# A change to a kernel

A Trainium2 kernel in raw Bass. Each change is traced through the code before it is run; then its result is given, and at the end why.

## The inputs

From the reference program:

~~~python
D_MODEL = 1024
BATCH = 1
SEQ = 512
DEPTH = 2
CTX_LEN = 256
GRID_W = 64
N_MIXERS = 4
N_GQA = (DEPTH + 3) // N_MIXERS
N_S5 = (DEPTH + 2) // N_MIXERS
N_SSD = (DEPTH + 1) // N_MIXERS
N_NA = DEPTH // N_MIXERS
N_MOD = 6
D_FF = 4 * D_MODEL
NORM_EPS = 1e-6
GQA_HEAD_DIM = 128
GQA_HEADS = D_MODEL // GQA_HEAD_DIM
GQA_KV_HEADS = 2
GQA_GROUP = GQA_HEADS // GQA_KV_HEADS
Q_BLOCK = 128
ROPE_THETA = 10000.0
S5_GROUP = 16
S5_GROUPS = D_MODEL // S5_GROUP
S5_STATE = 64
S5_DT_MIN = 0.001
S5_DT_MAX = 0.1
SSD_D_INNER = 2 * D_MODEL
SSD_HEAD_DIM = 64
SSD_HEADS = SSD_D_INNER // SSD_HEAD_DIM
SSD_GROUPS = 4
SSD_STATE = 128
SSD_CONV = 5
SSD_CHUNK = 128
SSD_CONV_CH = SSD_D_INNER + 2 * SSD_GROUPS * SSD_STATE
SSD_IN = SSD_D_INNER + SSD_CONV_CH + 2 * SSD_HEADS
SSD_DT_MIN = 0.001
SSD_DT_MAX = 0.1
NA_HEAD_DIM = 64
NA_HEADS = D_MODEL // NA_HEAD_DIM
NA_WIN_ROWS = 8
NA_WIN_COLS = 16
kernel_name = "hybrid_interleaved_flow_trunk"
~~~

The reference program's inputs, by name, type and shape:

~~~text
x: float32 [1, 512, 1024]
c: float32 [1, 1024]
ctx: float32 [1, 256, 1024]
c_ctx: float32 [1024]
ada_w: float32 [2, 1024, 6144]
ada_b: float32 [2, 6144]
norm_g: float32 [2, 4, 1024]
mlp_w1: float32 [2, 1024, 4096]
mlp_w2: float32 [2, 4096, 1024]
gqa_w_qkv: float32 [1, 1024, 1536]
gqa_q_norm: float32 [1, 128]
gqa_k_norm: float32 [1, 128]
gqa_w_o: float32 [1, 1024, 1024]
s5_a_re: float32 [1, 2, 64, 64]
s5_a_im: float32 [1, 2, 64, 64]
s5_log_dt: float32 [1, 2, 64]
s5_b_re: float32 [1, 2, 64, 64, 16]
s5_b_im: float32 [1, 2, 64, 64, 16]
s5_c_re: float32 [1, 2, 64, 16, 64]
s5_c_im: float32 [1, 2, 64, 16, 64]
s5_d: float32 [1, 1024]
s5_glu_w: float32 [1, 1024, 1024]
s5_glu_b: float32 [1, 1024]
ssd_w_in: float32 [0, 1024, 5184]
ssd_conv_w: float32 [0, 5, 3072]
ssd_conv_b: float32 [0, 3072]
ssd_dt_bias: float32 [0, 2, 32]
ssd_a_log: float32 [0, 2, 32]
ssd_d: float32 [0, 32]
ssd_norm_g: float32 [0, 2048]
ssd_w_out: float32 [0, 2048, 1024]
na_w_qkv: float32 [0, 1024, 3072]
na_rpb: float32 [0, 16, 15, 31]
na_w_o: float32 [0, 1024, 1024]
~~~

## The kernel

This version passes the check below. Parts that the changes do not touch are left out, as marked.

~~~python
import math
from contextlib import ExitStack
import numpy as np
import concourse.bass as bass
from concourse import mybir
F32 = mybir.dt.float32
F32R = mybir.dt.float32r
ACT = mybir.ActivationFunctionType
ALU = mybir.AluOpType
AX = mybir.AxisListType
P = 128
D = 1024
KT = D // P
SEQ, CTX = 512, 256
T = CTX + SEQ
CH = 8
NCC, NCL = CTX // CH, SEQ // CH
NCH = NCC + NCL
FF = 4 * D
EPS = 1e-6
HD = 128
HEADS, KVH = 8, 2
GROUPS, SC = 64, 16
NP = 64
UNIT = 2048
# ... lines 26 to 31 stand in the diff
PI_LO = TWO_PI - PI_HI - PI_MID
def build(nc, a, out):
    ctx = ExitStack()
    with ctx:
        sems = {}
        def sem(name):
            if name not in sems:
                sems[name] = ctx.enter_context(nc.semaphore(name))
            return sems[name]
        def sb(stack, name, shape, dt=F32):
            return stack.enter_context(nc.sbuf_tensor(name, shape, dt))
        ps = ctx.enter_context(nc.psum_tensor("ps", [P, 8, 512], F32))
        xT = sb(ctx, "xT", [P, KT, T])
        sq = sb(ctx, "sq", [P, 2, T])
        tmp = sb(ctx, "tmp", [P, 2, T])
        rst = sb(ctx, "rst", [P, T])
        consts = sb(ctx, "squares_rot", [P, 3 * P])
        ident, ones, rotm = consts[:, 0:P], consts[:, P:2 * P], consts[:, 2 * P:3 * P]
        cmask = sb(ctx, "cmask", [P, SC])
        dcol = sb(ctx, "dcol", [P, SC])
# ... lines 52 to 79 left out
        with ExitStack() as s:
            ytok = sb(s, "ytok", [P, CH, D])
            pv = sb(s, "pv", [P, 2 * GROUPS * SC + SC])
            qv = sb(s, "qv", [P, 2 * GROUPS, SC])
            powT = sb(s, "powT", [P, 2, 9, P])
            a8 = sb(s, "a8", [P, 2, 2, 2, 32])
            S = sb(s, "S", [P, 97 * P])
            with ExitStack() as s1:
                U = sb(s1, "U", [P, GROUPS, NCH])
                pw = sb(s1, "pw", [P, 2 * GROUPS, SC])
                qw = sb(s1, "qw", [P, 2 * GROUPS, SC])
                wp = sb(s1, "wp", [P, 8, P])
                wT = sb(s1, "wT", [P, 8, P])
                kf = sb(s1, "kf", [P, 2, 15 * SC])
                ml = sb(s1, "ml", [P, 8, CH, SC])
# ... lines 95 to 101 stand in the diff
        h1 = S[:, 0:KT * T].rearrange("p (k t c) -> p k t c", k=KT, t=CH)
        units = []
        def square_units(w, n0, n):
            v = w.rearrange("(k p) n -> p k n", p=P)
            return [(True, v[:, :, n0 + 256 * i:n0 + 256 * (i + 1)]) for i in range(n)]
        def ada_units(l, j0, j1):
            v = a["ada_w"][l].rearrange("(k p) n -> p k n", p=P)
            return [(False, v[:, :, 256 * i:256 * (i + 1)]) for i in range(4 * j0, 4 * j1)]
        first = ada_units(0, 0, 2) + square_units(a["gqa_w_qkv"][0], 0, 6) + ada_units(0, 2, 6) \
# ... lines 111 to 130 left out
        def groups_after(m):
            for l, m0, g0 in ((1, M_MLP1, G_MLP1), (0, M_MLP0, G_MLP0)):
                if m0 <= m < m0 + 2 * NG:
                    c = m - m0
                    if c == 2 * NG - 1:
                        return g0 + 10 * NG
                    return g0 + 2 + 10 * (c // 2) - (8 if c % 2 else 0) if c else g0 + 2
# ... lines 138 to 169 left out
        def mul_buf(t):
            return t[:, :, :].rearrange("p a b -> p (a b)")[:, 0:1024].rearrange("p (g t c) -> p g t c", g=8, t=CH)
        def per_t(t, b, d):
            g0 = d * GROUPS + 8 * b
            return t[:, g0:g0 + 8, :].unsqueeze(2).to_broadcast([P, 8, CH, SC])
        def power(r, b, d, inward):
            g0 = d * GROUPS + 8 * b
            lo = 0 if inward else 1
            v = powT[:, r, lo:lo + 8, g0:g0 + 8]
# ... lines 179 to 184 stand in the diff
            if is_b:
                v = S[:, 2048:2048 + 3072].rearrange("p (r s c) -> p r s c", r=3, s=NP)
                return v[:, lo:lo + 2, :, c].rearrange("p r s -> p (r s)")
            return S[:, C3 + 192 * c + NP * lo:C3 + 192 * c + NP * lo + P]
        att = [(hd, q0, nk) for hd in range(HEADS) for q0, nk in ((0, 2), (CTX, 6), (CTX + 256, 6))]
        def wide_units(u):
            return sum(nk == 6 for _, _, nk in att[:u])
        def tile64(i):
# ... lines 193 to 198 stand in the diff
            def x_rows(t, is_ctx):
                src = a["ctx" if is_ctx else "x"][0].rearrange("(j t) n -> t j n", t=CH)[t]
                nch = NCC if is_ctx else NCL
                per = P // nch
                tile = t // per + (0 if is_ctx else 2)
                return tile, xtok[nch * (t % per):nch * (t % per + 1), tile, :], src
            def load(n, src, k):
                sp.dma_start(slot_view(n, k), src).then_inc(sem(f"raw_landed{n % NRAW}"), 16)
            kinds = [s for s, _ in first]
            for is_ctx in (True, False):
                for t in range(CH):
                    tile, dst, src = x_rows(t, is_ctx)
                    sp.dma_start(dst, src).then_inc(sem(f"x_landed{tile}"), 16)
            for n, (is_split, src) in enumerate(first):
# ... lines 213 to 218 left out
                load(n, src, 8)
# ... lines 220 to 244 left out
            with sp.Fori(1, 6) as i:
                mlp0_double(i, True)
            n = base + 48
            mm = m + 24
            tail = [(w1v[0][13], 8), (w2v[0][12], 2), (w1v[0][14], 8), (w2v[0][13], 2),
                    (w1v[0][15], 8), (w2v[0][14], 2), (w2v[0][15], 2)]
            for c, (src, k) in enumerate(tail):
                if c < 4:
                    if c % 2:
                        sp.wait_ge(sem("ada_used"), 24 + 24 - 2 + c // 2 + 1)
                    else:
                        sp.wait_ge(sem("w_split"), mm - 2 + c // 2 + 1)
                else:
                    sp.wait_ge(sem("w_split"), mm + c - 4 + 1)
                load(n + c, src, k)
            assert n + 7 == N_GLU and mm + 7 == M_GLU
            sp.wait_ge(sem("x_added"), 2 * KT)
            for r, name in enumerate(("s5_b_re", "s5_b_im")):
                sp.dma_start(S[:, 1024 * r:1024 * (r + 1)],
                             a[name][0].rearrange("d g p c -> (d g) (p c)")).then_inc(sem("s5_in"), 16)
            for r, name in enumerate(("s5_c_re", "s5_c_im")):
                sp.dma_start(S[:, 6144 + 1024 * r:6144 + 1024 * (r + 1)],
# ... lines 267 to 271 left out
            with nc.allow_non_contiguous_dma(reason="1 KiB and 4 KiB of parameters"):
                sp.dma_start(dtl, a["s5_log_dt"][0].rearrange("d (g o) -> (d g) o", o=1)) \
                    .then_inc(sem("s5_in"), 16)
                dsrc = a["s5_d"][0].rearrange("(b s c) -> s c b", s=4, c=SC)
                for s in range(4):
                    sp.dma_start(dcol[32 * s:32 * s + SC, :], dsrc[s]).then_inc(sem("d_in"), 16)
            sp.wait_ge(sem("yT_ready"), KT)
            for c, (_, src) in enumerate(glu):
                load(N_GLU + c, src, 8)
# ... lines 281 to 286 left out
            with sp.Fori(0, LOOPS) as i:
                mlp1_double(i)
            for c, (src, k) in enumerate(((w1v[1][15], 8), (w2v[1][14], 2), (w2v[1][15], 2))):
                free_split(M_MLP1 + 29 + c - 4)
                load(N_MLP1 + 29 + c, src, k)
            ov = out[0].rearrange("(j t) n -> t j n", t=CH)
# ... lines 293 to 297 left out
            sp.wait_ge(sem("stored"), 16 * CH)
        @block.gpsimd
        def _(pool):
# ... lines 301 to 304 left out
            nc.gpsimd.memset(dcol[:, :], 0.0).then_inc(sem("d_zero"), 1)
            zero_y(KT)
            pool.wait_ge(sem("prep_over"), 1)
            pool.wait_ge(sem("h1_ready"), KT)
            for b in range(8):
                for d in range(2):
                    i = 2 * b + d
                    if i >= 1:
# ... lines 313 to 324 stand in the diff
            mm = nc.tensor.matmul
            def split_matmul(o, l_hi, l_lo, r_hi, r_lo, chunks, first_, last_):
                q = None
                for i, (lw, rw) in enumerate(((l_hi, r_hi), (l_hi, r_lo), (l_lo, r_hi))):
                    for c, (t0, n) in enumerate(chunks):
                        q = mm(o[:, c, :], lw, rw[:, t0:t0 + n], start=first_ and i == 0,
                               stop=last_ and i == 2)
                return q
# ... lines 333 to 335 left out
            def tiles(m, g0, k_tiles, width, moving, chunks, gi=0, wi=0, static=True, between=None):
# ... lines 337 to 340 left out
                for j in range(width // P):
                    g = g0 + j
# ... lines 343 to 353 left out
            def ada(n, col, ni=0):
                pe.wait_ge(sem(f"raw_landed{n % NRAW}"), 16 * (n // NRAW + 1) + ni)
                w = slot_view(n, 8)
                for j in range(2):
                    for k in range(KT):
                        q = mm(ps[:, 7, bass.ds(col + 2 * j, 2)], w[:, k, P * j:P * j + P], sil[:, :, k],
                               start=k == 0, stop=k == KT - 1)
                q.then_inc(sem("ada_used"), 1)
            def norm_sum(n):
                for k in range(KT):
                    pe.wait_ge(sem("sq_ready"), KT * n + k + 1)
                    for c, (t0, w) in enumerate(norm_chunks(n)):
                        q = mm(ps[:, c, 0:w], ones, sq[:, k % 2, t0:t0 + w], start=k == 0, stop=k == KT - 1)
# ... lines 367 to 369 left out
            nc.tensor.transpose(ps[:, 6, 0:90], rows[0:90, 0, :], ident[0:90, 0:90])
            nc.tensor.transpose(ps[:, 6, 128:224], rows[0:96, 1, :], ident[0:96, 0:96]).then_inc(sem("cols_ready"), 1)
            for r in range(6):
                pe.wait_ge(sem(f"x_landed{r}"), 16 * (4 if r < 2 else 2))
                for half in range(2):
# ... lines 375 to 377 left out
                    for k in range(4):
                        q = nc.tensor.transpose(ps[:, e % 6, P * k:P * k + P],
                                                xtok[:, r, P * (4 * half + k):P * (4 * half + k) + P], ident)
# ... lines 381 to 405 left out
            for hd in range(HEADS + KVH + 1):
                if hd < HEADS + KVH:
# ... lines 408 to 410 left out
                    for c, (t0, w) in enumerate(L0):
                        q = mm(ps[:, 2 * (hd % 2) + c, 0:w], ones, sq[:, hd % 2, t0:t0 + w], start=True, stop=True)
# ... lines 413 to 423 left out
            def scores(t):
                hd, q0, nk = att[t // 2]
# ... lines 426 to 430 left out
                for c, (t0, w) in enumerate(chunks):
                    q = mm(ps[:, 2 * (t % 2) + c, 0:w], lhs, key[:, t0:t0 + w], start=True, stop=True)
# ... lines 433 to 435 left out
            for u, (hd, q0, nk) in enumerate(att):
# ... lines 437 to 439 left out
                for t in (2 * u, 2 * u + 1):
# ... lines 441 to 445 left out
                    for kt in range(nk):
                        o = 256 * (kt % 2) + P * (t % 2)
                        q = nc.tensor.transpose(ps[:, 4 + kt // 2, o:o + P], sq[:, t % 2, P * kt:P * kt + P], ident)
# ... lines 449 to 454 left out
                for kt in range(nk):
                    q = mm(ps[:, 7, 0:256], vt[:, kt, HD * (hd // 4):HD * (hd // 4) + HD],
# ... lines 457 to 464 left out
            def mlp(l, m0, g0, n0, chunks):
# ... lines 466 to 472 left out
                def double(i, with_ada, static=False):
                    for st in range(2):
                        c = 2 * st
                        z_unit(m0 + 1 + c, g0 + 2 + 10 * st, static, 20 * i, 4 * i)
                        adas = [lambda o=o: ada(n0 + 2 + 4 * st + 2 * o, MODC + 4 * (c + o) + 16 * i, 32 * i)
                                for o in range(2)] if with_ada else None
                        y_unit(st, m0 + 2 + c, g0 + 4 + 10 * st, 4 * i, static, 20 * i, 4 * i, adas)
                z_unit(m0, g0)
                with pe.Fori(0, 6) as i:
                    double(i, l == 0)
                double(6, False, True)
                z_unit(m0 + 29, g0 + 142)
                y_unit(14, m0 + 30, g0 + 144)
                y_unit(15, m0 + 31, g0 + 152)
# ... lines 487 to 491 left out
            def turn(i, srcs, name="turned"):
                if i >= 4:
                    pe.wait_ge(sem("turn_taken"), i - 3)
                for c, (src, p, w) in enumerate(srcs):
                    q = nc.tensor.transpose(ps[0:w, i % 4, P * c:P * c + p], src, ident[0:p, 0:p])
# ... lines 497 to 504 left out
            for v, (lo, is_b) in enumerate(((1, True), (0, True), (0, False), (1, False))):
                for c0 in range(0, SC, 4):
                    turn(i, [(bc_src(lo, is_b, c), P, P) for c in range(c0, c0 + 4)])
                    i += 1
            pe.wait_ge(sem("turn_taken"), i)
            pe.wait_ge(sem("h1_ready"), KT)
            for t in range(CH):
                for half in range(2):
                    turn(i, [(h1[:, 4 * half + k, t, :], P, NCH) for k in range(4)])
                    i += 1
            pe.wait_ge(sem("turn_taken"), i)
            for b in range(16):
                if i >= 4:
                    pe.wait_ge(sem("turn_taken"), i - 3)
                for c in range(4):
                    q = nc.tensor.transpose(ps[:, i % 4, NCH * c:NCH * c + NCH],
                                            htok[0:NCH, 4 * b + c, :, :].rearrange("p t c -> p (t c)"),
                                            ident[0:NCH, 0:NCH])
# ... lines 523 to 553 stand in the diff
                    if i2 >= 2:
                        pe.wait_ge(sem("ml_taken"), i2 - 1)
                    for t in range(4):
                        tt = 4 * (h % 2) + t
                        q = nc.tensor.transpose(ps[:, 5 + h % 2, P * t:P * t + P],
                                                kf[:, h // 2, SC * (7 - tt):SC * (7 - tt) + P], ident)
                    q.then_inc(sem("ml_ready"), 1)
                pe.wait_ge(sem("ml_taken"), 4 * b + 4)
                for hf in range(2):
                    i2 = 2 * b + hf
                    if i2 >= 1:
                        pe.wait_ge(sem("yl_taken"), i2)
                    for g in range(4):
# ... lines 567 to 575 stand in the diff
                        pe.wait_ge(sem("ys_taken"), i2 - 3)
# ... lines 577 to 583 stand in the diff
                if k >= 4:
                    pe.wait_ge(sem("g_ready"), k - 3)
                for t in range(CH):
                    q = nc.tensor.transpose(ps[:, 4 + k % 4, NCL * t:NCL * t + NCL], ytok[0:NCL, t, P * k:P * k + P],
                                            ident[0:NCL, 0:NCL])
                q.then_inc(sem("yT_ready"), 1)
            pe.wait_ge(sem("h_split"), 3 * KT)
            for u in range(4):
                tiles(M_GLU + u, G_GLU + 2 * u, KT, 256, h_tile, L1)
# ... lines 593 to 600 left out
            for r in range(4):
                for half in range(2):
                    for k in range(4):
                        q = nc.tensor.transpose(ps[:, 2 * r + half, P * k:P * k + P],
                                                xT[:, 4 * half + k, CTX + P * r:CTX + P * r + P], ident)
                    q.then_inc(sem("oT_ready"), 1)
        @block.scalar
        def _(act):
            A_ = nc.scalar.activation
            act.dma_start(consts[:, :], a["consts"][:, 0:3 * P]).then_inc(sem("const_in"), 16)
            act.dma_start(cmask[:, :], a["consts"][:, 3 * P:3 * P + SC]).then_inc(sem("const_in"), 16)
            act.dma_start(rope[:, 0:2 * SEQ], a["consts"][:, 3 * P + SC:]).then_inc(sem("rope_in"), 16)
            for r0, src in ((0, a["c"][0]), (8, a["c_ctx"]), (16, a["norm_g"]), (80, a["s5_glu_b"]),
                            (88, a["gqa_q_norm"]), (89, a["gqa_k_norm"])):
                names = " ".join("abc"[:len(src.shape)])
                flat = src.rearrange(f"{names} -> ({names})") if len(src.shape) > 1 else src
# ... lines 617 to 620 left out
            def split_hi(m, n, mi=0, ni=0):
# ... lines 622 to 624 left out
                A_(w_hi[:, m % 2, :], raw[:, n % NRAW, :], ACT.Copy).then_inc(sem("w_hi_done"), 1)
            def norm_rstd(n, src_ready):
                ch = norm_chunks(n)
                w = sum(c[1] for c in ch)
                for k in range(KT):
# ... lines 630 to 632 left out
                    A_(sq[:, k % 2, 0:w], norm_src(n, k), ACT.Square).then_inc(sem("sq_ready"), 1)
                act.wait_ge(sem("sq_used"), KT * (n + 1))
                A_(by_chunk(rst[:, 0:w], ch), banks(0, ch), ACT.Ln, bias=epsc[:, :], scale=1.0 / D) \
                    .then_inc(sem("rln_done"), 1)
                act.wait_ge(sem("rln_done"), n + 1)
                A_(rst[:, 0:w], rst[:, 0:w], ACT.Exp, scale=-0.5).then_inc(sem("rstd_ready"), 1)
            def h_heads(base, w):
                for k in range(KT):
                    act.wait_ge(sem("h_full"), base + k + 1)
                    A_(h_hi[:, k, 0:w], tmp[:, k % 2, 0:w], ACT.Copy).then_inc(sem("h_hi_done"), 1)
            for r in range(6):
                if r == 0:
                    act.wait_ge(sem("cols_taken"), 1)
                    A_(sil[:, :, :].rearrange("p v k -> p (v k)"), cols[:, 0:16], ACT.Silu).then_inc(sem("sil_ready"), 1)
                act.wait_ge(sem("xT_ready"), 2 * r + 1)
                A_(xT[:, 0:4, P * r:P * r + P], ps[:, (2 * r) % 6, :].rearrange("p (k t) -> p k t", k=4), ACT.Copy) \
# ... lines 649 to 659 left out
            def head_square(hd):
# ... lines 661 to 663 left out
                A_(sq[:, hd % 2, :], qk[:, hd, :], ACT.Square).then_inc(sem("hsq_ready"), 1)
            act.wait_ge(sem("sq_used"), KT)
            head_square(0)
            for hd in range(HEADS + KVH):
# ... lines 668 to 672 left out
                A_(by_chunk(tmp[:, hd % 2, :], L0), banks(2 * (hd % 2), L0), ACT.Ln, bias=epsc[:, :], scale=1.0 / HD) \
                    .then_inc(sem("hln_done"), 1)
                act.wait_ge(sem("hln_done"), hd + 1)
                A_(tmp[:, hd % 2, :], tmp[:, hd % 2, :], ACT.Exp, scale=-0.5).then_inc(sem("hrstd_ready"), 1)
            act.wait_ge(sem("acc_taken"), 10)
            split_hi(6, 8 + 6 + 16)
            def softmax_exp(t):
# ... lines 680 to 684 left out
                A_(by_chunk(sq[:, t % 2, 0:P * nk], ch), banks(2 * (t % 2), ch), ACT.Exp,
# ... lines 686 to 688 left out
            for u, (hd, q0, nk) in enumerate(att):
# ... lines 690 to 692 left out
                for b in ((0, 2) if nk == 6 else (0,)):
                    q = A_(pT[:, u % 2, 2 * b:2 * b + 2, :], ps[:, 4 + b, :].rearrange("p (k t) -> p k t", k=2), ACT.Copy)
# ... lines 695 to 699 left out
                A_(h_hi[:, hd, q0:q0 + 256], ps[:, 7, 0:256], ACT.Copy) \
# ... lines 701 to 705 left out
            def y_there(g0):
                def f(k):
                    act.wait_ge(sem("acc_taken"), g0 + k + 1)
# ... lines 709 to 716 left out
            def mlp(l, m0, g0, n0, chunks, period):
                w = sum(c[1] for c in chunks)
                def z_tile(j, group, g, gi=0, zi=0, wi=0, static=True):
# ... lines 720 to 723 left out
                    A_(by_chunk(sq[:, j, 0:w], chunks), ring(g, chunks), ACT.Relu).then_inc(sem("relu_done"), 1)
# ... lines 725 to 727 left out
                    A_(a_hi[:, 2 * (group % 2) + j, 0:w], tmp[:, j, 0:w], ACT.Copy).then_inc(sem("a_hi_done"), 1)
# ... lines 729 to 734 left out
                z_unit(0, g0)
                def double(i, rel, static, last=False):
                    for st in range(2):
                        c = 2 * st
                        split_hi(m0 + 2 + c, nn(c + 1, i, 0), 4 * i, 16 * (period // 4) * i)
                        z_unit(2 * rel + st + 1, g0 + 2 + 10 * st + (20 * rel), 20 * (i - rel), 0, 4 * (i - rel), static)
# ... lines 741 to 745 left out
                with act.Fori(1, 6 if period == 8 else 7) as i:
                    double(i, 1, False)
                if period == 8:
                    n = n0 + 49
                    for st in range(2):
                        split_hi(m0 + 26 + 2 * st, n + 1 + 2 * st)
                        z_unit(13 + st, g0 + 122 + 10 * st)
# ... lines 753 to 757 left out
                z_unit(15, g0 + 142)
                split_hi(m0 + 31, n + 2)
            mlp(0, M_MLP0, G_MLP0, N_MLP0, L0, 8)
            norm_rstd(3, y_there(G_GLU - 8))
            norm_rstd(4, x_updated(KT))
            act.wait_ge(sem("s5_in"), 16 * 7)
            A_(dtc, dtl, ACT.Exp).then_inc(sem("dt_ready"), 1)
            act.wait_ge(sem("lam_dt"), 1)
            A_(mag, lr, ACT.Exp).then_inc(sem("mag_ready"), 1)
            act.wait_ge(sem("angles"), 1)
            A_(sn, ang, ACT.Sin)
# ... lines 769 to 792 stand in the diff
                act.wait_ge(sem("g_ready"), k + 1)
                A_(h_hi[:, k, 0:SEQ], ybuf[:, k, 0:SEQ], ACT.Copy).then_inc(sem("h_hi_done"), 1)
            for u in range(4):
                split_hi(M_GLU + u, N_GLU + u) if u == 0 else None
                if u + 1 < 4:
                    split_hi(M_GLU + u + 1, N_GLU + u + 1)
                else:
                    split_hi(M_MLP1, N_MLP1)
                for j in range(2):
# ... lines 802 to 805 left out
                    A_(sq[:, j, 0:SEQ], ring(g, L1)[:, 0, :], ACT.Sigmoid, bias=cols[:, 80 + 2 * u + j:81 + 2 * u + j]) \
# ... lines 807 to 813 left out
            for r in range(4):
                act.wait_ge(sem("oT_ready"), 2 * r + 1)
                A_(xtok[:, r, 0:512], ps[:, 2 * r, :], ACT.Copy).then_inc(sem("o_act"), 1)
        @block.vector
        def _(dve):
# ... lines 819 to 821 left out
            CP = nc.vector.tensor_copy
            linked = [0]
            def link(q):
                linked[0] += 1
                q.then_inc(sem("dve_step"), 1)
                dve.wait_ge(sem("dve_step"), linked[0])
# ... lines 828 to 834 left out
            def mods(l, j, c0):
                b = adab[:, 48 * l + 8 * j:48 * l + 8 * j + 8].unsqueeze(2).to_broadcast([P, KT, 2])
                q = TT(mod[:, l, j, :, :], ps[:, 7, MODC + 16 * j:MODC + 16 * j + 16].rearrange("p (k v) -> p k v", v=2),
                       b, ALU.add)
                if j == 2 or j == 5:
                    link(q)
                    g = gain(l, 1 if j == 2 else 3)
                    q = TT(coef[:, l, 1 if j == 2 else 3, :, :], mod[:, l, j, :, :], g, ALU.mult)
                elif j == 1 or j == 4:
                    link(q)
                    q = STT(coef[:, l, 0 if j == 1 else 2, :, :], mod[:, l, j, :, :], 1.0, gain(l, 0 if j == 1 else 2),
                            ALU.add, ALU.mult)
                q.then_inc(sem("mod_ready"), 1)
            def gain(l, i):
                c0 = 16 + (4 * l + i) * KT
                return cols[:, c0:c0 + KT].unsqueeze(2).to_broadcast([P, KT, 2])
            def apply_norm(l, i, n, base, segs, x0, w, split=True):
                dve.wait_ge(sem("rstd_ready"), n + 1)
                def rest(k):
                    dve.wait_ge(sem("h_hi_done"), base + k + 1)
                    TT(h_lo[:, k, 0:w], tmp[:, k % 2, 0:w], h_hi[:, k, 0:w].bitcast(F32), ALU.subtract) \
                        .then_inc(sem("h_split"), 1)
                for k in range(KT):
# ... lines 858 to 861 left out
                    link(TT(tmp[:, k % 2, 0:w], xT[:, k, x0:x0 + w], rst[:, 0:w], ALU.mult))
                    for t0, m, v in segs:
                        src = tmp[:, k % 2, t0:t0 + m]
                        dst = src
                        if not split:
                            nch = m // CH
                            c0 = 0 if v else NCC
                            dst = h1[:, k, :, c0:c0 + nch]
                            src = src.rearrange("p (t c) -> p t c", t=CH)
                        q = TS(dst, src, coef[:, l, 2 * i, k, v:v + 1], mod[:, l, 3 * i, k, v:v + 1], ALU.mult, ALU.add)
# ... lines 872 to 876 left out
            def add_branch(l, i, n, xbase, segs, x0, w):
                dve.wait_ge(sem("rstd_ready"), n + 1)
                for k in range(KT):
                    if k >= 2:
                        dve.wait_ge(sem("x_added"), xbase + k - 1)
                    for t0, m, v in segs:
                        q = STT(tmp[:, k % 2, t0:t0 + m], ybuf[:, k, t0:t0 + m], coef[:, l, 2 * i + 1, k, v:v + 1],
                                rst[:, t0:t0 + m], ALU.mult, ALU.mult)
                    link(q)
                    TT(xT[:, k, x0:x0 + w], xT[:, k, x0:x0 + w], tmp[:, k % 2, 0:w], ALU.add).then_inc(sem("x_added"), 1)
# ... lines 887 to 913 left out
            for hd in range(HEADS + KVH):
# ... lines 915 to 917 left out
                STT(qh, qh, cols[:, g:g + 1], tmp[:, hd % 2, :], ALU.mult, ALU.mult).then_inc(sem("q_normed"), 1)
                dve.wait_ge(sem("rot_ready"), hd + 1)
                TT(tmp[:, hd % 2, 0:SEQ], ps[:, 4 + hd % 2, :], rope[:, SEQ:2 * SEQ], ALU.mult).then_inc(sem("q_sin"), 1)
                link(TT(qh[:, CTX:T], qh[:, CTX:T], rope[:, 0:SEQ], ALU.mult))
                dve.wait_ge(sem("q_sin"), hd + 1)
                TT(qh[:, CTX:T], qh[:, CTX:T], tmp[:, hd % 2, 0:SEQ], ALU.add).then_inc(sem("q_roped"), 1)
# ... lines 924 to 944 left out
            for u, (hd, q0, nk) in enumerate(att):
# ... lines 946 to 959 left out
                TT(h_lo[:, hd, q0:q0 + 256], ps[:, 7, 0:256],
                   h_hi[:, hd, q0:q0 + 256].bitcast(F32), ALU.subtract).then_inc(sem("o_taken"), 1)
            for u in range(4):
                split_lo(7 + u)
                for j in range(2):
                    g = G_WO + 2 * u + j
                    dve.wait_ge(sem("acc_ready"), g + 1)
                    CP(by_chunk(ybuf[:, 2 * u + j, :], L0), ring(g, L0)).then_inc(sem("acc_taken"), 1)
            add_branch(0, 0, 1, 0, SEG0, 0, T)
            apply_norm(0, 1, 2, KT, SEG0, 0, T)
            def mlp(l, m0, g0, chunks):
# ... lines 971 to 983 left out
                def y_unit(group, g, gi=0, static=True):
                    for j in range(KT):
# ... lines 986 to 991 left out
                        TT(y, y, ring(g + j, chunks), ALU.add).then_inc(sem("acc_taken"), 1)
# ... lines 993 to 1029 left out
            link(STT(t2_, kk, -PI_LO, t1_, ALU.mult, ALU.add))
            link(TS(ang, t2_, 3.1415925, -3.1415925, ALU.min, ALU.max))
            link(STT(t0_, ang, -1.0, ang, ALU.mult, ALU.max))
            TS(ang2, t0_, -1.0, math.pi / 2, ALU.mult, ALU.add).then_inc(sem("angles"), 1)
            dve.wait_ge(sem("mag_ready"), 1)
            dve.wait_ge(sem("sin_ready"), 1)
            pw9 = lambda r, e: flat_tok[:, (r * 9 + e) * P:(r * 9 + e) * P + NP]
# ... lines 1037 to 1039 left out
            link(TT(pw9(1, 1), mag, sn, ALU.mult))
            ar, ai = pw9(0, 1), pw9(1, 1)
            for e in range(2, 9):
# ... lines 1043 to 1045 left out
                link(TT(den, pw9(1, e - 1), ar, ALU.mult))
                TT(pw9(0, e), t0_, t1_, ALU.subtract)
                link(TT(pw9(1, e), t2_, den, ALU.add))
            pw2 = flat_tok[:, 0:18 * P].rearrange("p (n u s) -> p n u s", u=2, s=NP)
            CP(pw2[:, :, 1, :], pw2[:, :, 0, :])
            TS(arm1, ar, -1.0, None, ALU.add)
            TT(t0_, are, are, ALU.mult)
            link(TT(t1_, aim, aim, ALU.mult))
            link(TT(t2_, t0_, t1_, ALU.add))
            link(nc.vector.reciprocal(den, t2_))
            TT(t0_, arm1, are, ALU.mult)
            link(TT(t1_, ai, aim, ALU.mult))
            link(TT(t2_, t0_, t1_, ALU.add))
            link(TT(cre, t2_, den, ALU.mult))
            TT(t0_, ai, are, ALU.mult)
            link(TT(t1_, arm1, aim, ALU.mult))
            link(TT(t2_, t0_, t1_, ALU.subtract))
            link(TT(cim, t2_, den, ALU.mult))
            br = S[:, 0:1024].rearrange("p (s c) -> p s c", s=NP)
            bi = S[:, 1024:2048].rearrange("p (s c) -> p s c", s=NP)
            bb = S[:, 2048:5120].rearrange("p (r s c) -> p r s c", r=3, s=NP)
            f1 = S[:, 5120:6144].rearrange("p (s c) -> p s c", s=NP)
            wide = lambda v: v.unsqueeze(2).to_broadcast([P, NP, SC])
            link(TT(bb[:, 1, :, :], br, wide(cre), ALU.mult))
            link(TT(f1, bi, wide(cim), ALU.mult))
            link(TT(bb[:, 1, :, :], bb[:, 1, :, :], f1, ALU.subtract))
            link(TT(bb[:, 2, :, :], br, wide(cim), ALU.mult))
            link(TT(f1, bi, wide(cre), ALU.mult))
            link(TT(bb[:, 2, :, :], bb[:, 2, :, :], f1, ALU.add))
            TS(S[:, 2048:3072], S[:, 4096:5120], -1.0, None, ALU.mult)
            c3 = S[:, C3:C3 + 3072].rearrange("p (c r s) -> p c r s", r=3, s=NP)
            cr, ci = (S[:, 6144 + 1024 * r:7168 + 1024 * r].rearrange("p (c s) -> p c s", s=NP) for r in range(2))
            CP(c3[:, :, 0, :], cr)
            TS(c3[:, :, 1, :], ci, -1.0, None, ALU.mult)
            TS(c3[:, :, 2, :], cr, -1.0, None, ALU.mult)
            nc.vector.memset(pv[:, 2 * GROUPS * SC:], 0.0).then_inc(sem("prep_ready"), 1)
            i = 0
            def taken(q):
                q.then_inc(sem("turn_taken"), 1)
            for r in range(2):
                for e0, ne in ((0, 4), (4, 4), (8, 1)):
                    dve.wait_ge(sem("turned"), i + 1)
                    taken(CP(powT[:, r, e0:e0 + ne, :], ps[:, i % 4, 0:P * ne].rearrange("p (e n) -> p e n", n=P)))
                    i += 1
            for dst in (pw[:, :, :], qw[:, :, :], pv[:, 0:2 * GROUPS * SC].rearrange("p (g c) -> p g c", c=SC), qv[:, :, :]):
                for c0 in range(0, SC, 4):
                    dve.wait_ge(sem("turned"), i + 1)
                    taken(CP(dst[:, :, c0:c0 + 4], ps[:, i % 4, :].rearrange("p (c n) -> p n c", c=4)))
                    i += 1
            dve.wait_ge(sem("turn_taken"), i)
            for g2 in range(2):
                p = slice(64 * g2, 64 * g2 + 64)
                for r in range(2):
                    src = powT[p, r, 8, :].rearrange("p (d q g) -> p d q g", d=2, g=2)[:, :, :, g2]
                    if r == 0:
                        CP(a8[p, 0, :, 0, :], src)
                        CP(a8[p, 0, :, 1, :], src)
                    else:
                        TS(a8[p, 1, :, 0, :], src, -1.0, None, ALU.mult)
                        q = CP(a8[p, 1, :, 1, :], src)
# ... lines 1106 to 1108 left out
            for t in range(CH):
                for half in range(2):
                    dve.wait_ge(sem("turned"), i + 1)
                    taken(CP(htok[0:NCH, 32 * half:32 * half + 32, t, :],
                             ps[0:NCH, i % 4, :].rearrange("p (g c) -> p g c", c=SC)))
                    i += 1
            for b in range(16):
                dve.wait_ge(sem("turned"), i + 1)
                taken(CP(U[:, 4 * b:4 * b + 4, :], ps[:, i % 4, 0:4 * NCH].rearrange("p (g n) -> p g n", g=4)))
                i += 1
            dve.wait_ge(sem("turn_taken"), i)
# ... lines 1120 to 1149 stand in the diff
                kp = ps[:, 2, :].rearrange("p (d q n) -> p d q n", d=2, q=2)
                CP(kf[:, :, 0:P], kp[:, 0, :, :])
                CP(kf[:, :, P:15 * SC], kp[:, 1, :, SC:P])
                for qd in range(2):
                    q = TS(sdm[:, qd, :], cmask[:, :], dcol[:, 2 * b + qd:2 * b + qd + 1], None, ALU.mult)
# ... lines 1155 to 1197 stand in the diff
                    y = ytok[0:NCL, :, g0:g0 + 4 * SC].rearrange("p t (g c) -> p g t c", g=4)
                    dve.wait_ge(sem("yl_taken"), 16)
                    TT(y, y, ps[0:NCL, (2 * b + hf) % 4, :].rearrange("p (g t c) -> p g t c", g=4, t=CH), ALU.add) \
                        .then_inc(sem("ys_taken"), 1)
            for k in range(KT):
                dve.wait_ge(sem("h_hi_done"), 2 * KT + k + 1)
                TT(h_lo[:, k, 0:SEQ], ybuf[:, k, 0:SEQ], h_hi[:, k, 0:SEQ].bitcast(F32), ALU.subtract) \
                    .then_inc(sem("h_split"), 1)
            split_lo(M_GLU)
            for u in range(4):
                split_lo(M_GLU + u + 1)
                for j in range(2):
                    g = G_GLU + 2 * u + j
                    dve.wait_ge(sem("sig_ready"), 2 * u + j + 1)
                    TT(ybuf[:, 2 * u + j, 0:SEQ], ybuf[:, 2 * u + j, 0:SEQ], sq[:, j, 0:SEQ], ALU.mult) \
# ... lines 1213 to 1218 left out
            for r in range(4):
                dve.wait_ge(sem("oT_ready"), 2 * r + 2)
                CP(xtok[:, r, 512:1024], ps[:, 2 * r + 1, :]).then_inc(sem("o_dve"), 1)
# ... lines 1222 to 1224 left out
def shape_constants():
    ident = np.eye(P, dtype=np.float32)
# ... lines 1227 to 1233 left out
    mask = (np.arange(P)[:, None] % 32 == np.arange(SC)[None, :]).astype(np.float32)
    half = HD // 2
    inv = (1.0 / (10000.0 ** (np.arange(0, half, 2, dtype=np.float32) / half))).astype(np.float32)
    tok = (np.arange(NCL)[None, :] * CH + np.arange(CH)[:, None]).reshape(-1)
    ang = np.concatenate([np.outer(np.tile(inv, 2), (tok // 64).astype(np.float32)),
                          np.outer(np.tile(inv, 2), (tok % 64).astype(np.float32))]).astype(np.float32)
    return np.concatenate([ident, ones, rot, mask, np.cos(ang), np.sin(ang)], axis=1).astype(np.float32)
# ... lines 1241 to 1255 left out
~~~

## The check

Each version is built for the chip and then run in the instruction-level simulator with its race detector on. The run must end, and the outputs must be finite and agree with the reference within bounds. A version can fail by a data race, a semaphore race, a deadlock, NaN or inf, wrong values, a read of memory that it has not written, or a refusal by the build. The simulator fills memory that was never written with NaN and refuses most reads of bytes that still belong to an earlier tile.

## Change 1, to the kernel above

~~~diff
--- before.py
+++ after.py
@@ -26,6 +26,7 @@
 NRAW = 4
 MODC = 384
 TWO_PI = 2 * math.pi
+SCAN_INCS = 4
 MAGIC = 1.5 * 2 ** 23
 PI_HI, PI_MID = 6.28125, 0.0019350051879882812
 C3 = 8192
@@ -95,7 +96,7 @@
                 sdm = sb(s1, "sdm", [P, 2, SC])
             with ExitStack() as s1:
                 sst = sb(s1, "sst", [P, 2, GROUPS, NCL])
-                xv = sb(s1, "xv", [P, 2, 8, P])
+                xv = sb(s1, "xv", [P, 2, 2, 8, P])
         flat_tok = ytok[:, :, :].rearrange("p t n -> p (t n)")
         htok = flat_tok.rearrange("p (g t c) -> p g t c", g=GROUPS, t=CH)
         Sv = S[:, :].rearrange("p (i d r q) -> p i d r q", d=2, r=2, q=32)
@@ -179,6 +180,12 @@
             if (d == 0) == inward:
                 v = powT[:, r, lo:lo + 8, g0:g0 + 8][:, ::-1, :]
             return v.rearrange("p t g -> p g t").unsqueeze(3).to_broadcast([P, 8, CH, SC])
+        def xv_tile(b, d):
+            if b < 2:
+                return xv[:, b, d, :, :]
+            return S[:, 1024 * (2 * (b - 2) + d):1024 * (2 * (b - 2) + d) + 1024].rearrange("p (g n) -> p g n", g=8)
+        def xv_block(b, d):
+            return xv_tile(b, d).rearrange("p g (t c) -> p g t c", t=CH)
         def pow_src(r, e):
             return flat_tok[:, (r * 9 + e) * P:(r * 9 + e + 1) * P]
         def bc_src(lo, is_b, c):
@@ -193,6 +200,14 @@
             return S[:, 11456 + 64 * i:11456 + 64 * (i + 1)]
         are, aim, dtl, dtc = S[:, 11264:11328], S[:, 11328:11392], S[:, 11392:11393], S[:, 11393:11394]
         lr, li, mag, ang, ang2, sn, cs, t0_, t1_, t2_, den, cre, cim, arm1, kk = (tile64(i) for i in range(15))
+        def restack(eng, copy, d, g2, r):
+            eng.wait_ge(sem("scan"), SCAN_INCS * NCH)
+            eng.wait_ge(sem("yl_ready"), 16)
+            src = Sv[64 * g2:64 * g2 + 64, NCC:NCH, d, r, :]
+            if d == 1:
+                src = src[:, ::-1, :]
+            dst = sst[64 * r:64 * r + 64, d, :, :].rearrange("p (q g) n -> p n q g", g=2)[:, :, :, g2]
+            copy(dst, src).then_inc(sem("restacked" if eng is nc.vector else "restacked_act"), 1)
         block = ctx.enter_context(nc.Block())
         @block.sync
         def _(sp):
@@ -313,12 +328,25 @@
                         pool.wait_ge(sem("wp_sum"), i)
                     nc.gpsimd.tensor_tensor(mul_buf(tmp), per_t(qw, b, d), power(1, b, d, True), ALU.mult) \
                         .then_inc(sem("m2_ready"), 1)
-            for b in range(8):
-                for d in range(2):
-                    i = 16 + 2 * b + d
-                    pool.wait_ge(sem("wp_sum"), i)
-                    nc.gpsimd.tensor_tensor(mul_buf(tmp), per_t(qv, b, d), power(1, b, d, False), ALU.mult) \
-                        .then_inc(sem("m2_ready"), 1)
+            pvv = pv[:, 0:2 * GROUPS * SC].rearrange("p (g c) -> p g c", c=SC)
+            pool.wait_ge(sem("wp_sum"), 16)
+            pool.wait_ge(sem("yl_ready"), 16)
+            for j in range(16, 20):
+                b, d = (j - 16) // 2, j % 2
+                nc.gpsimd.tensor_tensor(mul_buf(sq), per_t(pvv, b, d), power(0, b, d, False), ALU.mult) \
+                    .then_inc(sem("m1_pool"), 1)
+                nc.gpsimd.tensor_tensor(mul_buf(tmp), per_t(qv, b, d), power(1, b, d, False), ALU.mult) \
+                    .then_inc(sem("m2_ready"), 1)
+                pool.wait_ge(sem("m1_pool"), j - 15)
+                pool.wait_ge(sem("m2_ready"), j + 1)
+                nc.gpsimd.tensor_tensor(xv_block(b, d), mul_buf(sq), mul_buf(tmp), ALU.add).then_inc(sem("xv_pool"), 1)
+                pool.wait_ge(sem("xv_pool"), j - 15)
+            for j in range(20, 32):
+                b, d = (j - 16) // 2, j % 2
+                if j > 20:
+                    pool.wait_ge(sem("wp_sum"), 16 + j - 20)
+                nc.gpsimd.tensor_tensor(mul_buf(tmp), per_t(qv, b, d), power(1, b, d, False), ALU.mult) \
+                    .then_inc(sem("m2_ready"), 1)
             zero_y(3 * KT)
         @block.tensor
         def _(pe):
@@ -523,31 +551,32 @@
                 q.then_inc(sem("turned"), 1)
                 i += 1
             pe.wait_ge(sem("turn_taken"), i)
-            for b in range(8):
-                for d in range(2):
-                    j = 2 * b + d
-                    pe.wait_ge(sem("wp_sum"), j + 1)
-                    if j >= 1:
-                        pe.wait_ge(sem("wT_taken"), j)
+            def input_matrices(j):
+                b, d = j // 2, j % 2
+                pe.wait_ge(sem("wp_sum"), j + 1)
+                if j >= 1:
+                    pe.wait_ge(sem("wT_taken"), j)
+                for g in range(8):
+                    q = nc.tensor.transpose(ps[:, g // 4, P * (g % 4):P * (g % 4) + P], wp[:, g, :], ident)
+                q.then_inc(sem("wT_ready"), 1)
+                if d == 0 and b >= 1:
+                    pe.wait_ge(sem("kf_taken"), b)
+                for g in range(8):
+                    g0 = SC * (GROUPS * d + 8 * b + g)
+                    c0 = 256 * d + P * (g // 4)
+                    q = mm(ps[32 * (g % 4):32 * (g % 4) + 32, 2, c0:c0 + P], pv[:, g0:g0 + 32], wp[:, g, :],
+                           start=True, stop=True)
+                q.then_inc(sem("kf_ready"), 1)
+            def chunk_inputs(j):
+                pe.wait_ge(sem("wT_taken"), j + 1)
+                if j >= 1:
+                    pe.wait_ge(sem("bu_taken"), j)
+                for r in range(2):
                     for g in range(8):
-                        q = nc.tensor.transpose(ps[:, g // 4, P * (g % 4):P * (g % 4) + P], wp[:, g, :], ident)
-                    q.then_inc(sem("wT_ready"), 1)
-                    if d == 0 and b >= 1:
-                        pe.wait_ge(sem("kf_taken"), b)
-                    for g in range(8):
-                        g0 = SC * (GROUPS * d + 8 * b + g)
-                        c0 = 256 * d + P * (g // 4)
-                        q = mm(ps[32 * (g % 4):32 * (g % 4) + 32, 2, c0:c0 + P], pv[:, g0:g0 + 32], wp[:, g, :],
-                               start=True, stop=True)
-                    q.then_inc(sem("kf_ready"), 1)
-                    pe.wait_ge(sem("wT_taken"), j + 1)
-                    if j >= 1:
-                        pe.wait_ge(sem("bu_taken"), j)
-                    for r in range(2):
-                        for g in range(8):
-                            q = mm(ps[64 * (g % 2):64 * (g % 2) + 64, 3 + r, NCH * (g // 2):NCH * (g // 2) + NCH],
-                                   wT[:, g, NP * r:NP * r + NP], U[:, 8 * b + g, :], start=True, stop=True)
-                    q.then_inc(sem("bu_ready"), 1)
+                        q = mm(ps[64 * (g % 2):64 * (g % 2) + 64, 3 + r, NCH * (g // 2):NCH * (g // 2) + NCH],
+                               wT[:, g, NP * r:NP * r + NP], U[:, 8 * (j // 2) + g, :], start=True, stop=True)
+                q.then_inc(sem("bu_ready"), 1)
+            def within_chunks(b):
                 pe.wait_ge(sem("kf_taken"), b + 1)
                 for h in range(4):
                     i2 = 4 * b + h
@@ -567,9 +596,20 @@
                         q = mm(ps[0:NCL, 7, P * g:P * g + P], U[:, 8 * b + 4 * hf + g, NCC:NCH],
                                ml[:, 4 * hf + g, :, :].rearrange("p t c -> p (t c)"), start=True, stop=True)
                     q.then_inc(sem("yl_ready"), 1)
-            pe.wait_ge(sem("restacked"), 8)
+            input_matrices(0)
+            for j in range(16):
+                if j + 1 < 16:
+                    input_matrices(j + 1)
+                chunk_inputs(j)
+                if j % 2:
+                    within_chunks(j // 2)
+            pe.wait_ge(sem("restacked"), 6)
+            pe.wait_ge(sem("restacked_act"), 2)
             for b in range(8):
-                pe.wait_ge(sem("wp_sum"), 16 + 2 * b + 2)
+                if b < 2:
+                    pe.wait_ge(sem("xv_pool"), 2 * b + 2)
+                else:
+                    pe.wait_ge(sem("wp_sum"), 16 + 2 * (b - 2) + 2)
                 for hf in range(2):
                     i2 = 2 * b + hf
                     if i2 >= 4:
@@ -577,7 +617,7 @@
                     for g in range(4):
                         for d in range(2):
                             q = mm(ps[0:NCL, i2 % 4, P * g:P * g + P], sst[:, d, 8 * b + 4 * hf + g, :],
-                                   xv[:, d, 4 * hf + g, :], start=d == 0, stop=d == 1)
+                                   xv_tile(b, d)[:, 4 * hf + g, :], start=d == 0, stop=d == 1)
                     q.then_inc(sem("ys_ready"), 1)
             pe.wait_ge(sem("ys_taken"), 16)
             for k in range(KT):
@@ -769,24 +809,36 @@
             A_(cs, ang2, ACT.Sin).then_inc(sem("sin_ready"), 1)
             def turned(i):
                 act.wait_ge(sem("turned"), i + 1)
-            i = 22
-            act.wait_ge(sem("turn_taken"), 22)
-            for b in range(8):
-                for d in range(2):
-                    j = 2 * b + d
-                    act.wait_ge(sem("wT_ready"), j + 1)
-                    if j >= 1:
-                        act.wait_ge(sem("bu_ready"), j)
-                    A_(wT[:, :, :], ps[:, 0:2, :].rearrange("p a (b n) -> p (a b) n", n=P), ACT.Copy) \
-                        .then_inc(sem("wT_taken"), 1)
-                for h in range(4):
-                    act.wait_ge(sem("ml_ready"), 4 * b + h + 1)
-                    if h == 0 and b >= 1:
-                        act.wait_ge(sem("yl_ready"), 2 * b)
-                    src = ps[:, 5 + h % 2, :].rearrange("p (t g c) -> p t g c", t=4, g=4)[:, :, :, 0:SC]
-                    dst = ml[:, 4 * (h // 2):4 * (h // 2) + 4, 4 * (h % 2):4 * (h % 2) + 4, :] \
-                        .rearrange("p g t c -> p t g c")
-                    A_(dst, src, ACT.Copy).then_inc(sem("ml_taken"), 1)
+            def matrices_out(j):
+                act.wait_ge(sem("wT_ready"), j + 1)
+                if j >= 1:
+                    act.wait_ge(sem("bu_ready"), j)
+                A_(wT[:, :, :], ps[:, 0:2, :].rearrange("p a (b n) -> p (a b) n", n=P), ACT.Copy) \
+                    .then_inc(sem("wT_taken"), 1)
+            matrices_out(0)
+            for j in range(16):
+                if j + 1 < 16:
+                    matrices_out(j + 1)
+                b, d = j // 2, j % 2
+                act.wait_ge(sem("bu_ready"), j + 1)
+                for r in range(2):
+                    src = ps[:, 3 + r, 0:4 * NCH].rearrange("p (q n) -> p n q", n=NCH)
+                    q0 = 4 * b
+                    if d == 0:
+                        q = A_(Sv[:, 1:1 + NCH, 0, r, q0:q0 + 4], src, ACT.Copy)
+                    else:
+                        A_(Sv[:, 1:1 + NCC, 1, r, q0:q0 + 4][:, ::-1, :], src[:, 0:NCC, :], ACT.Copy)
+                        q = A_(Sv[:, 1 + NCC:1 + NCH, 1, r, q0:q0 + 4][:, ::-1, :], src[:, NCC:NCH, :], ACT.Copy)
+                q.then_inc(sem("bu_taken"), 1)
+                if d:
+                    for hf in range(2):
+                        act.wait_ge(sem("yl_ready"), 2 * b + hf + 1)
+                        g0 = SC * (8 * b + 4 * hf)
+                        A_(ytok[0:NCL, :, g0:g0 + 4 * SC].rearrange("p t (g c) -> p g t c", g=4),
+                           ps[0:NCL, 7, :].rearrange("p (g t c) -> p g t c", g=4, t=CH), ACT.Copy) \
+                            .then_inc(sem("yl_taken"), 1)
+            for d in range(2):
+                restack(act, lambda o, i_: A_(o, i_, ACT.Copy), d, 1, 0)
             for k in range(KT):
                 act.wait_ge(sem("yT_ready"), k + 1)
                 A_(ybuf[:, k, 0:SEQ], ps[:, 4 + k % 4, :], ACT.Gelu_apprx_tanh).then_inc(sem("g_ready"), 1)
@@ -1120,30 +1172,27 @@
             dve.wait_ge(sem("prep_over"), 1)
             dve.wait_ge(sem("d_in"), 16 * 4)
             nc.vector.memset(Sv[:, 0, :, :, :], 0.0).then_inc(sem("s_zero"), 1)
-            def products(j, b, d, par, inward, dst):
-                if j:
-                    dve.wait_ge(sem("wp_sum"), j)
-                link(TT(mul_buf(sq), per_t(par, b, d), power(0, b, d, inward), ALU.mult))
+            def products(j, par, inward, dst, reader, n):
+                b, d = (j % 16) // 2, j % 2
+                own = j if j < 16 else j - 4
+                if j == 20:
+                    dve.wait_ge(sem("xv_pool"), 4)
+                    dve.wait_ge(sem("restacked_act"), 2)
+                if own:
+                    dve.wait_ge(sem("wp_sum"), own)
+                TT(mul_buf(sq), per_t(par, b, d), power(0, b, d, inward), ALU.mult).then_inc(sem("m1_ready"), 1)
+                dve.wait_ge(sem("m1_ready"), own + 1)
                 dve.wait_ge(sem("m2_ready"), j + 1)
+                if n >= 1:
+                    dve.wait_ge(sem(reader), n)
                 TT(dst, mul_buf(sq), mul_buf(tmp), ALU.add).then_inc(sem("wp_sum"), 1)
             pvv = pv[:, 0:2 * GROUPS * SC].rearrange("p (g c) -> p g c", c=SC)
             wp4 = wp[:, :, :].rearrange("p g (t c) -> p g t c", t=CH)
+            def in_products(j):
+                products(j, pw, True, wp4, "kf_ready", j)
+            in_products(0)
+            in_products(1)
             for b in range(8):
-                for d in range(2):
-                    j = 2 * b + d
-                    if j >= 1:
-                        dve.wait_ge(sem("kf_ready"), j)
-                    products(j, b, d, pw, True, wp4)
-                    dve.wait_ge(sem("bu_ready"), j + 1)
-                    for r in range(2):
-                        src = ps[:, 3 + r, 0:4 * NCH].rearrange("p (q n) -> p n q", n=NCH)
-                        q0 = 4 * b
-                        if d == 0:
-                            q = CP(Sv[:, 1:1 + NCH, 0, r, q0:q0 + 4], src)
-                        else:
-                            CP(Sv[:, 1:1 + NCC, 1, r, q0:q0 + 4][:, ::-1, :], src[:, 0:NCC, :])
-                            q = CP(Sv[:, 1 + NCC:1 + NCH, 1, r, q0:q0 + 4][:, ::-1, :], src[:, NCC:NCH, :])
-                    q.then_inc(sem("bu_taken"), 1)
                 dve.wait_ge(sem("kf_ready"), 2 * b + 2)
                 if b >= 1:
                     dve.wait_ge(sem("ml_ready"), 4 * b)
@@ -1155,43 +1204,40 @@
                 link(q)
                 link(TT(kf[:, :, 7 * SC:8 * SC], kf[:, :, 7 * SC:8 * SC], kp[:, 1, :, 0:SC], ALU.add))
                 TT(kf[:, :, 7 * SC:8 * SC], kf[:, :, 7 * SC:8 * SC], sdm[:, :, :], ALU.add).then_inc(sem("kf_taken"), 1)
-                for hf in range(2):
-                    dve.wait_ge(sem("yl_ready"), 2 * b + hf + 1)
-                    g0 = SC * (8 * b + 4 * hf)
-                    CP(ytok[0:NCL, :, g0:g0 + 4 * SC].rearrange("p t (g c) -> p g t c", g=4),
-                       ps[0:NCL, 7, :].rearrange("p (g t c) -> p g t c", g=4, t=CH)).then_inc(sem("yl_taken"), 1)
+                if b + 1 < 8:
+                    in_products(2 * b + 2)
+                for h in range(4):
+                    dve.wait_ge(sem("ml_ready"), 4 * b + h + 1)
+                    if h == 0 and b >= 1:
+                        dve.wait_ge(sem("yl_ready"), 2 * b)
+                    src = ps[:, 5 + h % 2, :].rearrange("p (t g c) -> p t g c", t=4, g=4)[:, :, :, 0:SC]
+                    dst = ml[:, 4 * (h // 2):4 * (h // 2) + 4, 4 * (h % 2):4 * (h % 2) + 4, :] \
+                        .rearrange("p g t c -> p t g c")
+                    CP(dst, src).then_inc(sem("ml_taken"), 1)
+                if b + 1 < 8:
+                    in_products(2 * b + 3)
             dve.wait_ge(sem("bu_taken"), 16)
             dve.wait_ge(sem("s_zero"), 1)
             t1 = rst[:, 0:P].rearrange("p (d r q) -> p d r q", d=2, r=2)
             t2 = rst[:, P:2 * P].rearrange("p (d r q) -> p d r q", d=2, r=2)
             def scan_step(i, c):
                 prev, cur = Sv[:, i, :, :, :], Sv[:, i + 1, :, :, :]
-                prev2 = [Sv[:, i, :, 1 - r, :] for r in range(2)]
                 TT(t1, a8[:, 0], prev, ALU.mult).then_inc(sem("scan"), 1)
-                for r in range(2):
-                    q = TT(t2[:, :, r, :], a8[:, 1, :, r, :], prev2[r], ALU.mult)
-                q.then_inc(sem("scan"), 1)
+                TT(t2, a8[:, 1], prev[:, :, ::-1, :], ALU.mult).then_inc(sem("scan"), 1)
                 dve.wait_ge(sem("scan"), c + 1)
                 TT(cur, cur, t1, ALU.add).then_inc(sem("scan"), 1)
                 dve.wait_ge(sem("scan"), c + 3)
                 TT(cur, cur, t2, ALU.add).then_inc(sem("scan"), 1)
                 dve.wait_ge(sem("scan"), c + 4)
-            with dve.Fori(0, NCH) as i:
-                scan_step(i, 4 * i)
+            for i_ in range(NCH):
+                scan_step(i_, SCAN_INCS * i_)
             for d in range(2):
-                for g2 in range(2):
-                    for r in range(2):
-                        src = Sv[64 * g2:64 * g2 + 64, NCC:NCH, d, r, :]
-                        if d == 1:
-                            src = src[:, ::-1, :]
-                        dst = sst[64 * r:64 * r + 64, d, :, :].rearrange("p (q g) n -> p n q g", g=2)[:, :, :, g2]
-                        CP(dst, src).then_inc(sem("restacked"), 1)
+                for g2, r in ((0, 0), (0, 1), (1, 1)):
+                    restack(nc.vector, CP, d, g2, r)
             for b in range(8):
                 for d in range(2):
-                    j = 16 + 2 * b + d
-                    if b >= 1:
-                        dve.wait_ge(sem("ys_ready"), 2 * b)
-                    products(j, b, d, pvv, False, xv[:, d, :, :].rearrange("p g (t c) -> p g t c", t=CH))
+                    if b >= 2:
+                        products(16 + 2 * b + d, pvv, False, xv_block(b, d), "restacked", 6)
                 for hf in range(2):
                     dve.wait_ge(sem("ys_ready"), 2 * b + hf + 1)
                     g0 = SC * (8 * b + 4 * hf)
~~~

### Trace

1. The hunks in order.
- `SCAN_INCS = 4` is added.
- `xv` grows to `[P, 2, 2, 8, P]`.
- `xv_tile` and `xv_block` place b<2 in `xv` and b>=2 in `S`.
- `restack` is a shared helper on `scan`, `yl_ready`, `restacked` and `restacked_act`.
- Pool now builds products 16..19 whole, using `m1_pool` and `xv_pool`, and half of 20..31.
- PE is split into `input_matrices`, `chunk_inputs` and `within_chunks`, with matrices one j ahead (banks 0-7).
- ACT takes over the `Sv` copies (`bu_taken`), the `ytok` copies (`yl_taken`) and two restacks. It gives up the `ml` copies and the `turn_taken` 22 wait.
- DVE gets reordered products, the `ml` copies, an unrolled scan with a reversed operand, and six restacks.

2. Space. `xv` is 2*2*8*128*4 = 16384 B and `sst` is 32768 B, so the second inner stack needs 49152 B. The first inner stack holds U 24576, pw 8192, qw 8192, wp 4096, wT 4096, kf 1920, ml 4096 and sdm 128, or 55296 B. The peak does not move. In stack order `sst` lies over U and pw, and `xv` lies over qw, wp and wT.

3. Does Pool write `xv` too early? It waits `wp_sum` 16 and `yl_ready` 16. The first means DVE has written wp for j=15 and passed `m2_ready` 16, so the Pool reads of qw have ended. The 16th `yl_ready` sits on the last matmul of `within_chunks(7)`, after `chunk_inputs(15)` and `input_matrices(15)`. The Trainium skill's TensorE page says matmuls start and complete in program order, so wp and wT are no longer read. ACT's last wT write precedes `chunk_inputs(15)` through `wT_taken` 16. The two waits cover the overlay.

4. Pool scratch at j=16: sq and tmp were last read by DVE's sum 15, covered by `wp_sum` 16. Its add waits `m1_pool` 1 and `m2_ready` 17, which are exactly its own two products. `xv_pool` 1 is then awaited before j=17 rewrites sq. At j=19 the values are 4, 20 and 4. Pool j=20 writes tmp after `xv_pool` 4, and j=21 waits `wp_sum` 17.

5. DVE at j=20: own = 16, with waits `xv_pool` 4, `restacked_act` 2 and `wp_sum` 16. `m1_ready` goes from 16 to 17 against own+1 = 17, `m2_ready` 21 is Pool's j=20, and the sum gives `wp_sum` 17. At j=31 own = 27, Pool needed `wp_sum` 27 before its product, and the last sum gives 28. PE waits 16+2*5+2 = 28 for b=7. The counts agree.

6. Does `xv_tile` in S destroy scan state? b=2,d=0 covers S[0:1024] and b=7,d=1 covers S[11264:12288], inside 12416. The remaining readers of Sv are the restacks. DVE waits `restacked` 6 in `products` and `restacked_act` 2 at j=20, so both engines have finished reading. Each b has its own region, so dropping the old `ys_ready` reader wait exposes nothing.

7. PE/ACT/DVE start-up. PE runs IM(0), IM(1), CI(0), IM(2), CI(1), WC(0), IM(3).
- IM(1) needs `wp_sum` 2; DVE's product 1 needs `kf_ready` 1 from IM(0).
- ACT's `matrices_out(1)` needs `wT_ready` 2 and `bu_ready` 1. CI(0) needs only `wT_taken` 1.
- IM(2) needs `wp_sum` 3, `wT_taken` 2 and `kf_taken` 1. DVE gives `kf_taken` 1 after `kf_ready` 2, then product 2.
- ACT's `matrices_out(2)` waits `bu_ready` 2 from CI(1), which needs `wT_taken` 2 and `bu_taken` 1, both available.
- WC(0) needs the DVE `ml` copies, which follow product 2 and do not need product 3.
- IM(3) needs product 3, issued after `ml_ready` 4, which WC(0) supplies.
No cycle appears.

8. Middle trip, b=3. DVE waits `kf_ready` 8 from IM(7), which follows WC(2). It then gives `kf_taken` 4 and product 8. IM(8) takes these before CI(7) and WC(3). ACT at j=7 runs `matrices_out(8)` on `wT_ready` 9 and `bu_ready` 8, then copies Sv, then waits `yl_ready` 7 and 8. At j=15 no further matrices are requested, and products 14 and 15 came from b=6.

9. Banks. Banks 0/1: IM(j) waits `wT_taken` j before overwriting what ACT read. Bank 2: IM(2b+2) waits `kf_taken` b+1. Banks 3/4: CI(j) waits `bu_taken` j, now incremented by ACT's last copy. Banks 5/6: PE waits `ml_taken` i2-1, so the copy two back is done. Bank 7: PE waits `yl_taken` i2. In the ys phase banks 0..3 follow `restacked` 6, which DVE reaches after `bu_taken` 16. Bank 2 also has `kf_taken` 8. No two engines share a bank.

10. Buffers kf and ml. DVE rewrites kf after `ml_ready` 4b, by which time PE has read all four uses. It rewrites ml at h=0 after `yl_ready` 2b. wp is rewritten after `kf_ready` j, which follows both the transposes and the kf matmuls of j-1.

11. ACT's Sv writes replace bytes of h1 and the S5 parameters. Who orders them? PE waits the full `turn_taken` before IM(0), and `wp_sum` 1 follows DVE's earlier S work. ACT follows `bu_ready` 1, so the removed wait on 22 is implied. DVE's zeroing touches index 0 only, while ACT writes 1..96. DVE's scan waits `bu_taken` 16. The r=0 copy has no increment of its own, but the ScalarE queue is strict FIFO and r=1 increments behind it. `ytok` writes follow PE's htok reads, and DVE adds only after `yl_taken` 16.

12. Scan. Increments per step are t1, t2, cur+t1 and cur+t2, so four. c+1 covers t1, c+3 adds t2 and the first update, and c+4 ends the step; the last is 384 = `SCAN_INCS * NCH`. `prev[:, :, ::-1, :]` gives index 1-r at r, matching the two removed products against `a8[:, 1]`. It has three free dims, like the broadcast `power` operands.

13. Restack. ACT does (g2=1, r=0) for both d; DVE does (0,0), (0,1), (1,1) for both: eight in all, counts 2 and 6. `sst` covers U, freed by `yl_ready` 16, and pw, whose DVE reads precede `scan` 384. The name is chosen by `eng is nc.vector`, with `nc.vector` passed by DVE and `act` by ACT. If that attribute were a fresh object each time, `restacked` would stay at 0 and hang. The printed lines do not show this; ordinary attribute identity gives 6.

14. Operands. Pool touches SBUF only. ACT reads PSUM, or SBUF in its two restacks, and writes fp32 to SBUF with at most three free dims, and DVE's `ml` copy has the same shape that ACT used.

15. Weighing. No fault is found. The riskiest new access is Pool's early write to `xv` over qw, wp and wT, closed by `pool.wait_ge(sem("yl_ready"), 16)` with `wp_sum` 16. Next is the reuse of S, closed by `dve.wait_ge(sem("restacked_act"), 2)`. A pass is expected; the identity test is the residual doubt.

Verdict before the run: it passes the check (chance of passing: 86 in 100).

### Result

The version passed the check.

## Why change 1 passed

A near version failed with a data race:

~~~text
RaceCondition: Single-core race (core 0)
WRITE(sst) without proper synchronization with prior op READ(U) which is PE instruction #6331, but this WRITE is only synchronized with PE instructions through #6330.
Prior Instruction I-5286 :  PE Matmult wait:S[yl_taken]>=14 out=[dt.float32@ps_set+3584:[[4096, 64], [1, 128]]] in=[dt.float32@ml_set:[[1024, 128], [1, 128]], dt.float32@U_set+5408:[[6144, 128], [1, 64]]] start_tensor_calc=True stop_tensor_calc=True tile_size=(128, 64) tile_position=(0, 0) 
[cut]
~~~

From that version to this one:

~~~diff
--- before.py
+++ after.py
@@ -203,4 +203,5 @@
         def restack(eng, copy, d, g2, r):
             eng.wait_ge(sem("scan"), SCAN_INCS * NCH)
+            eng.wait_ge(sem("yl_ready"), 16)
             src = Sv[64 * g2:64 * g2 + 64, NCC:NCH, d, r, :]
             if d == 1:
@@ -1177,4 +1178,5 @@
                 if j == 20:
                     dve.wait_ge(sem("xv_pool"), 4)
+                    dve.wait_ge(sem("restacked_act"), 2)
                 if own:
                     dve.wait_ge(sem("wp_sum"), own)
~~~

The easiest break is the restack. `sst` belongs to the second inner stack, so its 32768 bytes lie where `U` (24576) and `pw` (8192) lay. In the kernel before the change, DVE itself waited on `yl_ready` up to 16 for its `ytok` copies, so its later restacks followed the last read of `U`. The change moves those copies to ACT. DVE's nearest PE wait in its own code is then `ml_ready` 32, which reaches no further than PE's last transposes, and `bu_taken` 16 is given by ACT before ACT's own last `yl_ready` waits.

The line that restores the order is `eng.wait_ge(sem("yl_ready"), 16)` in `restack`. Without it, the near version reports WRITE(sst) against READ(U) in I-5286. The other line it lacked, the wait on `restacked_act`, comes after DVE's restacks and guards `S`, so it cannot order this write. That matmul waits `yl_taken` >= 14 and reads `U` at offset 5408 = 56*96 + 32: b=7, hf=0, g=0, the first matmul after the last transposes. This matches "only synchronized with PE instructions through #6330". The writer is not printed. It is likely a DVE restack with d=1, whose half of `sst` starts at element 4096; ACT had already waited `yl_ready` 16 in its loop.

The rule is the race detector's, taken from the message: a write over reused bytes must be ordered after every earlier read. The overlay and the counts come from the code.

The trace in hindsight. Step 13 decided it: "`sst` covers U, freed by `yl_ready` 16" is the protection that the near version lacked. It did not say that DVE had lost its own waits on `yl_ready` 15 and 16; the waits it keeps before its `ml` copies stop at 14. Step 15 placed the main risk in Pool's write to `xv`, a sound overlay check but not the one that the near run exposed. Recounted and holding: 55296 and 49152 bytes, `wp_sum` 28, scan 384, restacks 6 and 2. Step 13's open doubt about `eng is nc.vector` rested on a guess about attribute identity; the pass settles it, since a `restacked` stuck at 0 would hang PE. Timing and order on the chip: not run.

To carry over. When copies move from one engine to another, list the waits that leave with them, and check whether a later write by the old engine into reused SBUF relied on one of those waits to follow another engine's last read.
